# A change to a kernel

A Trainium2 kernel in raw Bass. Each change is traced through the code before it is run; then its result is given, and at the end why.

## The inputs

From the reference program:

~~~python
D_MODEL = 1024
BATCH = 1
SEQ = 512
DEPTH = 1
CHUNK = 64
N_META = 16
Q_BLOCK = 128
D_MIX = D_MODEL
FOX_HEADS = 8
FOX_HEAD_DIM = 64
FOX_WIDTH = FOX_HEADS * FOX_HEAD_DIM
HG_HEADS = 4
HG_EXPAND = 128
HG_HEAD_V = (D_MIX - FOX_WIDTH) // HG_HEADS
HG_K = HG_HEADS * HG_EXPAND
HG_V = HG_HEADS * HG_HEAD_V
D_FF = -(-8 * D_MODEL // (3 * 256)) * 256
EPS = 1e-6
MASK_VALUE = -1e30
LOG_F_MIN = -30.0
IN_SIZES = (FOX_WIDTH, FOX_WIDTH, FOX_WIDTH, FOX_HEADS, HG_K, HG_K, HG_V, HG_V)
IN_COLS = sum(IN_SIZES)
DEPTH_2 = 2
CONV_WIDTH = 3
D_CONV = D_MODEL
N_RET_HEADS = 4
RET_QK_DIM = 256
RET_V_DIM = 512
D_RET_QK = N_RET_HEADS * RET_QK_DIM
D_RET_V = N_RET_HEADS * RET_V_DIM
ROPE_BASE = 10000.0
RMS_EPS = 1e-6
GN_EPS = 1e-5
D_IN = 4 * D_CONV + 2 * D_RET_QK + 2 * D_RET_V + 2 * D_MODEL
_drawn_inputs = setup_inputs
def setup_inputs(seed=0):
    out = dict(first_inputs(seed))
    for name, value in second_inputs(seed + 1).items():
        if name != "x":
            out[name + "_2"] = value
    return out
def setup_inputs(seed=0):
    import zlib
    import numpy as np
    out = dict(_drawn_inputs(seed))
    spreads = {}
    factors = {'hgrn_norm_w': 2.788, 'conv_b_2': 3.374}
    for name, (base, spread) in spreads.items():
        noise = np.random.default_rng([zlib.crc32(name.encode()), seed]).standard_normal(out[name].shape)
        drawn = base * np.exp(spread * noise) if base else spread * noise
        out[name] = __import__('jax').numpy.asarray(drawn.astype(out[name].dtype))
    for name, factor in factors.items():
        out[name] = (out[name] * factor).astype(out[name].dtype)
    return out
~~~

## The kernel

This version passes the check below. Parts that the changes do not touch are left out, as marked.

~~~python
from contextlib import ExitStack
import concourse.bass as bass
from concourse import mybir
F32 = mybir.dt.float32
F32R = mybir.dt.float32r
BF16 = mybir.dt.bfloat16
I32 = mybir.dt.int32
ALU = mybir.AluOpType
ACT = mybir.ActivationFunctionType
AX = mybir.AxisListType
P = 128
D = 1024
KT = D // P
META = 16
SEQ = 512
L = META + SEQ
XT = SEQ // P
FF = 2816
FT = FF // P
HEADS = 4
EPS = 1e-6
GN_EPS = 1e-5
F_MIN = 9.357622968840175e-14
LEVELS = 7
Q_IN, Q_OUT, Q_FF, Q_DOWN, Q_B2 = 0, 7, 9, 20, 26
Q_HEAD, Q_CONV, Q_MERGE, Q_WO, Q_LAYER = 4, 16, 24, 30, 32
QUADS = Q_B2 + 2 * Q_LAYER
A_OUT, A_FF, A_DOWN, A_B2 = 14, 18, 40, 44
A_HEAD, A_CONV, A_MERGE, A_WO, A_LAYER = 10, 40, 56, 68, 72
V_MIX, V_FFN, V_FINAL, V_HNORM, V_LB, V_PRE, V_POST = 0, 8, 16, 24, 25, 29, 45
V_CW, V_CB, V_GN, V_BIAS = 61, 109, 125, 157
V_EPS = V_BIAS + 2 * 4 * Q_LAYER
V_COLS = V_EPS + 2
KEYS = [(0, META)] + [(META + P * i, META + P * (i + 1)) for i in range(XT)]
def build(nc, io):
    with ExitStack() as ctx:
        def sb(name, shape, dt=F32, scope=ctx):
            return scope.enter_context(nc.sbuf_tensor(name, shape, dt))
        def sem(name):
            return ctx.enter_context(nc.semaphore(name))
# ... lines 41 to 49 left out
        sq = sb("sq", [P, 2, L])
        ssum = sb("ssum", [P, L])
        rstd = sb("rstd", [P, L])
        meta2 = sb("meta2", [P, KT, META])
        ea = sb("ea", [P, 2, L])
        mix = ExitStack()
        proj = sb("proj", [P, 28, L], F32, mix)
# ... lines 57 to 65 left out
        gl, sgq, vt = (sb("hg_" + n, [P, L], F32, hg) for n in ("g", "sgq", "vt"))
        vn = sb("hg_vn", [P, 5, P], F32, hg)
# ... lines 68 to 74 left out
        act_carrier = sb("hg_act_carrier", [P, 1], F32, hg)
# ... lines 76 to 112 left out
        rh = sb("rh", [P, 4, L], F32R, ret)
# ... lines 114 to 116 left out
        om = sb("om", [P, 4, META], F32, ret)
        rl = sb("rl", [P, 4, L], F32R, ret)
# ... lines 119 to 128 left out
        ps = ctx.enter_context(nc.psum_tensor("ps", [P, 8, 512], F32))
        raw_full = [sem(f"raw_full{i}") for i in range(4)]
        hi_ready, lo_ready = sem("hi_ready"), sem("lo_ready")
        panel_done = sem("panel_done")
        half_done = sem("half_done")
        acc_free = [sem(f"acc_free{i}") for i in range(2)]
# ... lines 135 to 145 left out
        wff_hi, wff_lo, ff_psum, ff_abs, ff_ln, cum_ready = (sem(n) for n in (
            "wff_hi", "wff_lo", "ff_psum", "ff_abs", "ff_ln", "cum_ready"))
# ... lines 148 to 151 left out
        hg_sig, hg_f, hg_g, hg_vt, hg_vpsum, hg_vn, hg_exp_in, hg_exp_out = (sem("hg_" + n) for n in (
            "sig", "f_ready", "g_ready", "vt_ready", "v_psum", "v_nat", "exp_in", "exp_out"))
# ... lines 154 to 158 left out
        hg_kl, hg_gate = sem("hg_k_ready"), sem("hg_gate_ready")
# ... lines 160 to 163 left out
        osq_ready = sem("osq_ready")
# ... lines 165 to 168 left out
        def full(t):
            return t.rearrange("p (a b) -> p a b", a=2)
        def seq(t):
            return t[:, META:L].rearrange("p (a b) -> p a b", a=2)
        def acc(slot, n=L):
            return ps[:, 2 * slot:2 * slot + 2, 0:n // 2]
        def col(c, width=1):
            return vec[:, bass.ds(c, width)]
        def tile(t, i):
            return t[:, bass.ds(i, 1), :].rearrange("p a b -> p (a b)")
        def scores(b):
            return ps[:, 2 * b:2 * b + 2, :].rearrange("p a b -> p (a b)")[:, 240:240 + L]
        def bias(quad, s):
            return col(4 * quad + (s + V_BIAS - 4 * Q_B2))
# ... lines 183 to 201 left out
        def _(pool):
# ... lines 203 to 221 left out
            def split_low(q, s):
                pool.wait_ge(hi_ready, 4 * q + (s + 1))
                nc.gpsimd.tensor_tensor(wl[:, s % 2, :], raw[:, s, :], wh[:, s % 2, :].bitcast(F32),
                                        ALU.subtract).then_inc(lo_ready, 1)
# ... lines 226 to 230 left out
            for dst, src in zip(staged_sel, (io["sel"][:, 0:4 * P], io["sel"][:, 4 * P:8 * P])):
                pool.dma_start(dst, src).then_inc(fox_loaded, 16)
            pool.dma_start(sq[:, 1, 0:P], io["causal"]).then_inc(fox_loaded, 16)
            with pool.Fori(0, HEADS) as hd:
                for s in range(4):
                    for l in (2 * s, 2 * s + 1):
                        pool.wait_ge(hg_exp_out, (LEVELS + 1) * hd + (l + 1))
                        if l >= 2:
                            pool.wait_ge(hg_s, LEVELS * hd + (l - 1))
                        nc.gpsimd.tensor_tensor(kl[:, l % 2, :], sgq[:, META:L], ek[:, l % 2, :],
                                                ALU.mult).then_inc(hg_kl, 1)
                    split_low(hd + 3 + (s + 2) // 4, (s + 2) % 4)
            for s in (2, 3):
# ... lines 244 to 248 left out
            for dst, name in ((cos, "cos"), (sin, "sin"), (decx, "decx"), (decm, "decm")):
                pool.dma_start(dst[:], io[name]).then_inc(tables_loaded, 16)
            pool.memset(mean_g[:], 1.0 / (4 * P)).then_inc(consts_set, 1)
            with pool.Fori(0, 2) as lay:
# ... lines 253 to 255 left out
                for k in range(4):
                    pool.wait_ge(post_ready, 4 * lay + (k + 1))
                    nc.gpsimd.tensor_tensor(h[:, 2 * k + 1, :], h[:, 2 * k + 1, :], y[:, 2 * k + 1, :],
                                            ALU.add).then_inc(h_odd, 1)
        @block.scalar
        def _(act):
            def split_ahead(quad, s):
                s2 = (s + 2) % 4
                act.wait_ge(raw_full[s2], 16 * quad + 16 * (1 + (s + 2) // 4))
                act.wait_ge(panel_done, 4 * quad + (s + 1))
                nc.scalar.activation(wh[:, s2 % 2, :], raw[:, s2, :], ACT.Copy).then_inc(hi_ready, 1)
            def split_value(index, slot, dst, vindex=None, c0=0):
                act.wait_ge(val_ready, (index if vindex is None else vindex) + 1)
                nc.scalar.activation(dst, val[:, slot, c0:L], ACT.Copy).then_inc(valhi_ready, 1)
            def squares(first, tile0=None):
                for k in range(KT):
                    if tile0 is not None:
                        act.wait_ge((h_even, h_odd)[k % 2], tile0 + (k // 2 + 1))
                    elif k % 2 == 0:
                        act.wait_ge(h_loaded[k // 2], 32 if k == 0 else 16)
                    act.wait_ge(sq_free, first + (k + 1))
                    nc.scalar.activation(sq[:, k % 2, :], h[:, k, :], ACT.Square).then_inc(sq_ready, 1)
            eps, gn_eps = col(V_EPS), col(V_EPS + 1)
            def take_root(nth, eps, c0=0):
                act.wait_ge(meansq_ready, nth + 1)
                view = seq if c0 else full
                nc.scalar.activation(view(rstd[:]), acc(2, L - c0), ACT.Sqrt, bias=eps).then_inc(root_ready, 1)
            squares(0)
            act.wait_ge(small_loaded, 16 * 5)
            nc.scalar.activation(wffh[:], wff_raw, ACT.Copy).then_inc(wff_hi, 1)
            take_root(0, eps)
            for s in range(2):
                act.wait_ge(raw_full[s], 16)
                nc.scalar.activation(wh[:, s, :], raw[:, s, :], ACT.Copy).then_inc(hi_ready, 1)
            for k in range(KT):
                split_value(k, k % 2, uh[:, k, :])
# ... lines 292 to 299 left out
            act.drain()
            nc.scalar.activation(ct, ct, ACT.Ln, bias=1.0).then_inc(ff_ln, 1)
            def evacuate(s, dst):
                nc.scalar.activation(full(dst), acc(s % 2), ACT.Copy).then_inc(acc_free[s % 2], 1)
            with act.Fori(0, 3) as q:
                for s in range(4):
                    split_ahead(q, s)
                    evacuate(s, tile(proj, 4 * q + (12 + s)))
            def head_sigmoids(hd):
                nc.scalar.activation(gl[:], tile(proj, hd + 16), ACT.Sigmoid, scale=-1.0)
                nc.scalar.activation(sgq[:], tile(proj, hd + 12), ACT.Sigmoid).then_inc(hg_sig, 1)
            act.drain()
            head_sigmoids(0)
            with act.Fori(0, HEADS) as hd:
                act.wait_ge(hg_f, hd + 1)
                nc.scalar.activation(gl[:], gl[:], ACT.Ln).then_inc(hg_g, 1)
                act.wait_ge(hg_min, hd + 1)
                nc.scalar.activation(em[:], em[:], ACT.Exp).then_inc(hg_mout, 1)
                for s, first in enumerate((24, 0, 4, 8)):
                    for l in (2 * s, 2 * s + 1):
                        act.wait_ge(hg_exp_in, (LEVELS + 1) * hd + (l + 1))
                        nc.scalar.activation(eq[:, l % 2, :], eq[:, l % 2, :], ACT.Exp)
                        nc.scalar.activation(ek[:, l % 2, :], ek[:, l % 2, :], ACT.Exp).then_inc(hg_exp_out, 1)
                    split_ahead(hd + 3, s)
                    evacuate(s, tile(proj, hd + first))
                act.wait_ge(hg_kl, (LEVELS + 1) * hd + (LEVELS + 1))
                nc.scalar.activation(act_carrier[:], eps, ACT.Copy)
                nc.scalar.activation(ea[:, 0, :], tile(proj, hd + 24), ACT.Sigmoid).then_inc(hg_gate, 1)
                head_sigmoids(hd + 1)
                act.wait_ge(hg_o, hd + 1)
                nc.scalar.activation(sq[:, 0, 0:SEQ], ps[:, 6, :], ACT.Square).then_inc(hg_sq, 1)
                act.wait_ge(hg_ss, hd + 1)
                nc.scalar.activation(rstd[:, 0:SEQ], ps[:, 7, :], ACT.Sqrt, bias=eps).then_inc(hg_root, 1)
            act.wait_ge(val_ready, 8 + HEADS)
            for k in range(HEADS):
                nc.scalar.activation(uh[:, 4 + k, META:L], proj[:, 24 + k, META:L], ACT.Copy)                    .then_inc(valhi_ready, 1)
            with act.Fori(0, 4) as hp:
                for n in range(8):
                    b, i = n % 2, n % 4
                    nk = KEYS[i + 1][1]
                    act.wait_ge(negmax_ready, 8 * hp + (n + 1))
                    act.wait_ge(probsT_psum, 8 * hp + (n + 1))
                    act.wait_ge(heads_ready, 8 * hp + (n + 1))
                    nc.scalar.activation(probs[:, b, 0:nk], scores(b)[:, 0:nk], ACT.Exp,
# ... lines 344 to 353 left out
            with act.Fori(0, 11) as r:
                for s in range(4):
                    split_ahead(r + Q_FF, s)
                    if s % 2 == 0:
                        nc.scalar.activation(seq(ea[:, s // 2, :]), acc(0, SEQ), ACT.Sigmoid).then_inc(sig_ready, 1)
                    else:
                        j = s // 2
# ... lines 361 to 365 left out
            with act.Fori(0, 2) as lay:
# ... lines 367 to 372 left out
                with act.Fori(0, HEADS) as hd:
                    quad = 4 * hd + quad0
                    it = 4 * lay + hd
                    for s in range(4):
                        split_ahead(quad, s)
                        act.wait_ge(ret_used, 8 * it + (s + 1))
                        nc.scalar.activation(full(kq[:, s, :]), acc(s % 2), ACT.Identity,
                                             bias=bias(quad, s)).then_inc(acc_free[s % 2], 1)
                    for s in range(4):
                        split_ahead(quad + 1, s)
                        if s >= 2:
                            act.wait_ge(vt_psum, 4 * it + (s - 1))
                        nc.scalar.activation(full(vraw[:, s % 2, :]), acc(s % 2), ACT.Identity,
                                             bias=bias(quad + 1, s)).then_inc(acc_free[s % 2], 1)
                    for s in range(4):
                        split_ahead(quad + 2, s)
                        nc.scalar.activation(full(zg[s]), acc(s % 2), ACT.Sigmoid,
                                             bias=bias(quad + 2, s)).then_inc(sig_ready, 1)
                        if s == 1:
                            act.wait_ge(v_centred, it + 1)
                            nc.scalar.activation(rvh[0:META, 0, :], rvn[0:META, 0, :], ACT.Copy)
                            nc.scalar.activation(rvh[:, 1:4, :], rvn[:, 1:4, :], ACT.Copy).then_inc(vh_ready, 1)
                            for t, (ka, kb) in enumerate(KEYS[:4]):
                                act.wait_ge(sd_ready, 5 * it + (t + 1))
                                part = (slice(0, kb - ka), t, slice(ka, L))
                                nc.scalar.activation(sdh[part], sd[part], ACT.Copy).then_inc(sh_ready, 1)
                    for s in range(4):
                        split_value(i0 + 4 * hd + (8 + s), s % 2, rh[:, s, :], v0 + 4 * hd + (8 + s))
                        nc.scalar.activation(sq[:, s % 2, 0:META], om[:, s, :], ACT.Square)
                        nc.scalar.activation(sq[:, s % 2, META:L], ps[:, 4 + s, :], ACT.Square).then_inc(osq_ready, 1)
                    for s in range(4):
                        act.wait_ge(half_done, 4 * it + (s + 1))
                        act.wait_ge(ret_used, 8 * it + (2 * s + 1))
                        nc.scalar.activation(full(kq[:, 2 * s % 4, :]), acc(0), ACT.Copy).then_inc(acc_free[0], 1)
                        act.drain().then_inc(ret_ready, 1)
                        split_ahead(quad + 3, s)
                        act.wait_ge(ret_used, 8 * it + (2 * s + 2))
                        nc.scalar.activation(full(kq[:, 2 * s % 4 + 1, :]), acc(1), ACT.Copy).then_inc(acc_free[1], 1)
                        act.drain().then_inc(ret_ready, 1)
                        if s == 0:
                            take_root(6 * lay + hd + 4, gn_eps)
                with act.Fori(0, KT) as j:
                    quad = quad0 + Q_CONV + j
                    for s in range(4):
                        split_ahead(quad, s)
# ... lines 418 to 424 left out
                with act.Fori(0, 2) as r:
                    quad = quad0 + Q_MERGE + 3 * r
                    for n in range(12):
# ... lines 428 to 432 left out
                        if m == 0:
                            nc.scalar.activation(full(dst), acc(n % 2), ACT.Copy).then_inc(acc_free[n % 2], 1)
                        else:
                            nc.scalar.activation(full(dst), acc(n % 2), ACT.Sigmoid,
                                                 bias=bias(quad + n // 4, n % 4)).then_inc(acc_free[n % 2], 1)
                for k in range(KT):
                    act.wait_ge(y_ready, 8 * lay + (k + 3))
                    nc.scalar.activation(uh[:, k, :], y[:, k, :], ACT.Copy).then_inc(valhi_ready, 1)
                with act.Fori(0, 2) as r:
                    for s in range(4):
                        split_ahead(quad0 + Q_WO + r, s)
                        if s == 0:
                            act.wait_ge(vallo_ready, i0 + 40)
                        nc.scalar.activation(full(tile(y, 4 * r + s)), acc(s % 2), ACT.Copy)\
                            .then_inc(acc_free[s % 2], 1)
                take_root(6 * lay + 8, eps)
        @block.vector
        def _(dve):
            v = nc.vector
            def low_part(index, slot, dst, hi, c0=0):
                dve.wait_ge(valhi_ready, index + 1)
                v.tensor_tensor(dst, val[:, slot, c0:L], hi.bitcast(F32), ALU.subtract).then_inc(vallo_ready, 1)
                dve.drain()
            def inv_rms(nth, c0=0):
                dve.wait_ge(root_ready, nth + 2)
                v.reciprocal(rstd[:, c0:L], rstd[:, c0:L])
                dve.drain()
            def add_square(t, c0=0):
                t = t[:, c0:L]
                v.tensor_tensor(sq[:, 0, c0:L], t, t, ALU.mult)
                dve.drain()
                v.tensor_tensor(ssum[:, c0:L], ssum[:, c0:L], sq[:, 0, c0:L], ALU.add)
            def apply_norm(index, nth, src, wcol, c0):
                inv_rms(nth, c0)
                for k in range(KT + 1):
                    if k < KT:
                        v.scalar_tensor_tensor(val[:, k % 2, c0:L], src[:, k, c0:L], wcol(k), rstd[:, c0:L],
                                               ALU.mult, ALU.mult).then_inc(val_ready, 1)
                    if k >= 1:
                        low_part(index + (k - 1), (k - 1) % 2, ul[:, k - 1, c0:L], uh[:, k - 1, c0:L], c0)
# ... lines 473 to 476 left out
            apply_norm(0, 0, h, lambda k: col(V_MIX + k), 0)
            dve.wait_ge(ff_ln, 1)
            v.scalar_tensor_tensor(cz, cz, 0.0, ct, ALU.min, ALU.subtract)
            dve.wait_ge(consts_set, 2)
# ... lines 481 to 502 left out
            def head_start(hd):
                qh, kin = tile(proj, hd + 12), tile(proj, hd + 16)
                dve.wait_ge(hg_sig, hd + 1)
                v.tensor_scalar(kin, gl[:], lb1[:, bass.ds(hd, 1)], None, ALU.mult)
                dve.drain()
                v.tensor_scalar(gl[:], kin, -1.0, 1.0, ALU.mult, ALU.add)
                dve.drain()
                v.tensor_scalar(gl[:], gl[:], F_MIN, None, ALU.max).then_inc(hg_f, 1)
                v.tensor_copy(vt[:], tile(proj, hd + 20)).then_inc(hg_vt, 1)
                v.scalar_tensor_tensor(qh, qh, float(P) ** -0.5, sgq[:], ALU.mult, ALU.mult)
                dve.drain()
                v.tensor_copy(sgq[:], kin)
            head_start(0)
            with dve.Fori(0, HEADS) as hd:
                lev = (LEVELS + 1) * hd
                qh, kin = tile(proj, hd + 12), tile(proj, hd + 16)
                v.memset(amat[:], 0.0)
                dve.wait_ge(hg_vpsum, hd + 1)
                v.tensor_copy(vn[:, 1:5, :], ps[:, 4, :].rearrange("p (a b) -> p a b", a=4))
                v.tensor_copy(vn[0:META, 0, :], ps[0:META, 5, 0:P]).then_inc(hg_vn, 1)
                dve.wait_ge(hg_g, hd + 1)
                v.tensor_tensor_scan(pm[:], ones[:, 0:META], gl[:, 0:META], 0.0, ALU.mult, ALU.add)
                dve.drain()
                v.tensor_tensor(em[:], pm[:, META - 1:META].broadcast_to([P, META]), pm[:],
                                ALU.subtract).then_inc(hg_min, 1)
                def exponents(l):
                    b = l % 2
                    if l == 0:
                        v.tensor_tensor(eq[:, b, :], gl[:, META:L], odd[:], ALU.mult)
                        dve.drain()
                        v.tensor_scalar(ek[:, b, :], eq[:, b, :], -1.0, None, ALU.mult).then_inc(hg_exp_in, 1)
                        return
                    v.tensor_tensor_scan(eq[:, b, :], resets[:, l - 1, :], gl[:, META:L], 0.0, ALU.mult, ALU.add)
                    dve.drain()
                    w = 2 ** l
                    e3 = eq[:, b, :].rearrange("p (n b) -> p n b", b=w)
                    v.tensor_tensor(ek[:, b, :].rearrange("p (n b) -> p n b", b=w),
                                    e3[:, :, w - 1:w].broadcast_to([P, SEQ // w, w]), e3,
                                    ALU.subtract).then_inc(hg_exp_in, 1)
                exponents(0)
                dve.wait_ge(hg_mout, hd + 1)
                v.tensor_tensor(km[:], kin[:, 0:META], em[:], ALU.mult).then_inc(hg_km, 1)
                for l in range(LEVELS + 2):
                    b = l % 2
                    if l <= LEVELS:
                        if l < LEVELS:
                            if l >= 1:
                                dve.drain()
                                dve.wait_ge(hg_kl, lev + l)
                            exponents(l + 1)
                        dve.wait_ge(hg_exp_out, lev + (l + 1))
                        if l >= 2:
                            dve.wait_ge(hg_s, LEVELS * hd + (l - 1))
                        v.tensor_tensor(ql[:, b, :], qh[:, META:L], eq[:, b, :], ALU.mult).then_inc(hg_q, 1)
                    if 1 <= l <= LEVELS:
                        m = l - 1
                        dve.drain()
                        dve.wait_ge(hg_s, LEVELS * hd + l)
                        v.memset(carrier[:, m:m + 1], 0.0)
                        v.copy_predicated(amat.rearrange("p (a b) -> p a b", a=XT),
# ... lines 563 to 575 left out
                dve.drain()
                dve.wait_ge(hg_gate, hd + 1)
                v.tensor_tensor(ea[:, 0, :], tile(proj, hd + 24), ea[:, 0, :], ALU.mult)
                head_start(hd + 1)
# ... lines 580 to 583 left out
                dve.drain()
                v.tensor_tensor(tile(proj, hd + 24)[:, META:L], ot, ea[:, 0, META:L], ALU.mult).then_inc(val_ready, 1)
                dve.drain().then_inc(hg_inv, 1)
            dve.wait_ge(fox_loaded, 48)
# ... lines 588 to 596 left out
            dve.drain()
            def fox_step(hp, n, first=False):
                if n == 0:
                    v.tensor_copy(qs[:], tile(proj, hp))
# ... lines 601 to 652 left out
            with dve.Fori(0, 11) as r:
                for s in range(4):
                    j = s // 2
                    if s % 2 == 0:
                        dve.wait_ge(sig_ready, 2 * r + (j + 1))
                        v.tensor_tensor(seq(gs[:]), acc(0, SEQ), seq(ea[:, j, :]), ALU.mult).then_inc(acc_free[0], 1)
                        dve.drain()
                    else:
                        dve.wait_ge(panel_done, 4 * r + (4 * Q_FF + s + 1))
                        v.tensor_tensor(seq(val[:, j, :]), acc(1, SEQ), seq(gs[:]), ALU.mult).then_inc(acc_free[1], 1)
                        dve.drain().then_inc(val_ready, 1)
                        low_part(2 * r + (24 + j), j, tile(gl_, 2 * r + j), tile(gh, 2 * r + j), META)
            v.memset(ssum[:], 0.0)
            with dve.Fori(0, 2) as r:
                for t in range(4):
                    dve.wait_ge(panel_done, 12 * r + (4 * Q_DOWN + 3 * t + 3))
                    x = seq(tile(h, 4 * r + t))
                    v.tensor_tensor(x, acc(t % 2, SEQ), x, ALU.add).then_inc(acc_free[t % 2], 1)
                    dve.drain()
                    add_square(tile(h, 4 * r + t), c0=META)
# ... lines 673 to 678 left out
            with dve.Fori(0, 2) as lay:
# ... lines 680 to 684 left out
                with dve.Fori(0, HEADS) as hd:
# ... lines 686 to 688 left out
                    for n, dst in enumerate((kr, qr)):
                        dve.wait_ge(acc_free[0], a0 + (n + 2))
                        dve.wait_ge(acc_free[1], a0 + (n + 2))
                        x1, x2 = kq[:, 2 * n, :], kq[:, 2 * n + 1, :]
                        v.tensor_tensor(r1[:], x1, cos[:], ALU.mult)
# ... lines 694 to 699 left out
                        dve.drain()
                        v.tensor_tensor(dst[:, 1, :], r1[:], r2[:], ALU.add).then_inc(rope_ready, 1)
                        dve.drain()
                    def silu(s):
                        dve.wait_ge(sig_ready, 24 * lay + 4 * hd + (22 + s + 1))
                        v.scalar_tensor_tensor(full(zg[s]), acc(s % 2), bias(quad + 2, s), full(zg[s]),
                                               ALU.add, ALU.mult).then_inc(acc_free[s % 2], 1)
                    for j in range(4):
                        dve.wait_ge(vt_psum, 4 * it + (j + 1))
                        v.tensor_copy(rvn[:, 1:5, P * j:P * j + P], ps[:, 4, :].rearrange("p (a b) -> p a b", a=4))
                        v.tensor_copy(rvn[0:META, 0, P * j:P * j + P], ps[0:META, 5, 0:P]).then_inc(vn_ready, 1)
# ... lines 711 to 722 left out
                    silu(1)
                    dve.wait_ge(s_psum, 5 * it + 1)
                    dm = decm[:, bass.ds(hd, 1), :].rearrange("p a b -> p (a b)")
                    v.tensor_tensor(sd[0:META, 0, META:L], ps[0:META, 6, :], dm[:, META:L], ALU.mult)
                    v.tensor_tensor(sd[0:META, 0, 0:META], ps[0:META, 7, 0:META], dm[:, 0:META],
                                    ALU.mult).then_inc(sd_ready, 1)
                    for i in range(XT):
                        w = SEQ - P * i
                        dx = decx[:, bass.ds(hd, 1), :].rearrange("p a b -> p (a b)")
                        dve.wait_ge(s_psum, 5 * it + (i + 2))
                        v.tensor_tensor(sd[:, i + 1, META + P * i:L], ps[:, 4 + i % 2, 0:w], dx[:, 0:w],
                                        ALU.mult).then_inc(sd_ready, 1)
                    dve.drain()
                    dve.wait_ge(vh_ready, it + 1)
                    v.tensor_tensor(rvl[0:META, 0, :], rvn[0:META, 0, :], rvh[0:META, 0, :].bitcast(F32), ALU.subtract)
                    v.tensor_tensor(rvl[:, 1:4, :], rvn[:, 1:4, :], rvh[:, 1:4, :].bitcast(F32), ALU.subtract)
                    for t, (ka, kb) in enumerate(KEYS[:4]):
                        dve.wait_ge(sh_ready, 4 * it + (t + 1))
                        part = (slice(0, kb - ka), t, slice(ka, L))
                        v.tensor_tensor(sdl[part], sd[part], sdh[part].bitcast(F32), ALU.subtract)
                    dve.drain().then_inc(parts_ready, 1)
                    silu(2)
                    silu(3)
                    dve.wait_ge(o_psum_m, it + 1)
                    v.tensor_copy(om[:], ps[:, 7, 0:4 * META].rearrange("p (a b) -> p a b", a=4))\
                        .then_inc(om_ready, 1)
                    dve.drain()
                    for j in range(4):
                        gain = col(16 * lay + 4 * hd + (V_GN + j))
                        v.scalar_tensor_tensor(val[:, j % 2, 0:META], om[:, j, :], gain, zg[j][:, 0:META],
                                               ALU.mult, ALU.mult)
                        dve.wait_ge(o_psum, 4 * it + (j + 1))
                        out = ps[:, 4 + j, :]
                        v.scalar_tensor_tensor(val[:, j % 2, META:L], out, gain, zg[j][:, META:L],
                                               ALU.mult, ALU.mult).then_inc(val_ready, 1)
                        low_part(i0 + 4 * hd + (8 + j), j % 2, rl[:, j, :], rh[:, j, :])
                        if j:
                            dve.wait_ge(osq_ready, 4 * it + (j + 1))
                            v.tensor_tensor(ssum[:], sq[:, 0, :] if j == 1 else ssum[:], sq[:, j % 2, :], ALU.add)
                            dve.drain()
                    dve.drain().then_inc(ssum_ready, 1)
                    inv_rms(6 * lay + hd + 4)
                    for s in range(8):
                        dve.wait_ge(ret_ready, 8 * it + (s + 1))
                        v.tensor_tensor(kq[:, s % 4, :], kq[:, s % 4, :], rstd[:], ALU.mult)
                        dve.drain()
                        v.tensor_tensor(y[:, s, :], y[:, s, :], kq[:, s % 4, :], ALU.add).then_inc(ret_used, 1)
                with dve.Fori(0, KT) as j:
                    quad = quad0 + Q_CONV + j
                    a0 = A_LAYER * lay + 2 * j + (A_B2 + A_CONV)
                    dve.wait_ge(acc_free[0], a0 + 2)
                    dve.wait_ge(panel_done, 4 * quad + 2)
                    v.memset(cu[:, 0:2], 0.0)
                    v.scalar_tensor_tensor(full(cu[:, 2:L + 2]), acc(1), bias(quad, 1), full(eh[:]),
                                           ALU.add, ALU.mult).then_inc(acc_free[1], 1)
                    dve.drain()
                    cw = 24 * lay + j + V_CW
# ... lines 780 to 784 left out
                    dve.drain()
                    dve.wait_ge(panel_done, 4 * quad + 3)
                    v.scalar_tensor_tensor(full(cb_[:]), acc(0), bias(quad, 2), full(c2[:]),
                                           ALU.add, ALU.mult).then_inc(acc_free[0], 1)
                    dve.wait_ge(sig_ready, 24 * lay + j + (22 + 16 + 1))
                    v.scalar_tensor_tensor(full(cs[:]), acc(1), bias(quad, 3), full(ea[:, 1, :]),
                                           ALU.add, ALU.mult).then_inc(acc_free[1], 1)
                    dve.drain()
                    v.tensor_tensor(val[:, 0, :], cs[:], cb_[:], ALU.mult).then_inc(val_ready, 1)
                    low_part(i0 + 24 + j, 0, tile(cl, j), tile(ch, j))
                with dve.Fori(0, 2) as r:
                    a0 = A_LAYER * lay + 6 * r + (A_B2 + A_MERGE)
                    for t in range(4):
                        for n in range(3 * t + 1, 3 * t + 3):
                            dve.wait_ge(acc_free[n % 2], a0 + (n // 2 + 2))
                        yt = tile(y, 4 * r + t)
                        v.tensor_tensor(m1[:], ya[:, t % 2, :], g1[:, t % 2, :], ALU.mult)
                        v.tensor_tensor(m2[:], yt, g2[:, t % 2, :], ALU.mult)
                        dve.drain()
                        v.tensor_tensor(yt, m1[:], m2[:], ALU.add).then_inc(y_ready, 1)
                        dve.drain()
                for k in range(KT):
                    dve.wait_ge(valhi_ready, i0 + (33 + k))
                    v.tensor_tensor(ul[:, k, :], y[:, k, :], uh[:, k, :].bitcast(F32), ALU.subtract)\
                        .then_inc(vallo_ready, 1)
# ... lines 810 to 819 left out
                for k in range(KT + 1):
# ... lines 821 to 824 left out
                    if k % 2:
                        dve.drain()
                        v.tensor_tensor(h[:, k - 1, :], h[:, k - 1, :], y[:, k - 1, :], ALU.add).then_inc(h_even, 1)
                dve.drain()
        @block.tensor
        def _(pe):
# ... lines 831 to 840 left out
            pe.sem_inc(ret_used, 4)
            def product(slot, wslot, xh, xl, k0, k1, rows0, first, last, n, ready=None):
                half = n // 2
                c = L - n
                for k in range(k0, k1):
                    if ready is not None and k - k0 < ready[1]:
                        pe.wait_ge(vallo_ready, ready[0] + (k - k0 + 1))
                    wcol = slice(P * k, P * k + P)
                    for w, x, part in ((wh, xh, 0), (wh, xl, 1), (wl, xh, 2)):
                        for a in range(2):
                            out = mm(ps[:, 2 * slot + a, 0:half], w[:, wslot, wcol],
                                     x(rows0 + k - k0, c + a * half, c + (a + 1) * half),
                                     start=first and k == k0 and part == 0,
                                     stop=last and k == k1 - 1 and part == 2)
                return out
            def xu(t, off=0):
                return lambda k, a, b: t[:, k, a - off:b - off]
            def use_panel(quad, s, a, xh=xu(uh), xl=xu(ul), n=L, ready=None):
                pe.wait_ge(lo_ready, 4 * quad + (s + 1))
                pe.wait_ge(acc_free[s % 2], a + 1)
                product(s % 2, s % 2, xh, xl, 0, KT, 0, True, True, n, ready).then_inc(panel_done, 1)
            def sum_squares(first, nth):
                pe.wait_ge(root_ready, nth + 1)
                half = L // 2
                for k in range(KT):
                    pe.wait_ge(sq_ready, first + (k + 1))
                    for a in range(2):
                        out = mm(ps[:, 4 + a, 0:half], mean_d[:], sq[:, k % 2, a * half:(a + 1) * half],
                                 start=k == 0, stop=k == KT - 1)
                    out.then_inc(sq_free, 1)
                pe.drain().then_inc(meansq_ready, 1)
            def mean_square(sums, nth, weight, n=L):
                pe.wait_ge(root_ready, nth + 1)
                pe.wait_ge(ssum_ready, sums + 1)
                half, c = n // 2, L - n
                for a in range(2):
                    out = mm(ps[:, 4 + a, 0:half], weight[:], ssum[:, c + a * half:c + (a + 1) * half],
                             start=True, stop=True)
                out.then_inc(meansq_ready, 1)
            def transposes(src, done, blocks=KEYS):
                for n, (a, b) in enumerate(blocks):
                    dst = ps[0:b - a, 5, 0:P] if b - a == META else ps[:, 4, P * (n - 1):P * n]
                    out = nc.tensor.transpose(dst, src[:, a:b], ident[:])
                out.then_inc(done, 1)
            pe.wait_ge(consts_set, 1)
            sum_squares(0, 0)
            pe.wait_ge(consts_set, 2)
            pe.wait_ge(small_loaded, 16 * 5)
            pe.wait_ge(wff_lo, 1)
            pe.wait_ge(root_ready, 2)
            for k in range(KT):
                pe.wait_ge(vallo_ready, k + 1)
                for w, x, part in ((wffh, uh, 0), (wffh, ul, 1), (wffl, uh, 2)):
                    for a in range(2):
                        out = mm(ps[0:8, 4 + a, 0:L // 2], w[:, 8 * k:8 * k + 8], x[:, k, a * (L // 2):(a + 1) * (L // 2)],
                                 start=k == 0 and part == 0, stop=k == KT - 1 and part == 2)
            out.then_inc(ff_psum, 1)
            with pe.Fori(0, 3) as q:
                for s in range(4):
                    use_panel(q, s, 2 * q + s // 2)
            with pe.Fori(0, HEADS) as hd:
                last = LEVELS % 2
                def level_scores(l):
                    b = l % 2
                    pe.wait_ge(hg_kl, (LEVELS + 1) * hd + (l + 1))
                    pe.wait_ge(hg_q, (LEVELS + 1) * hd + (l + 1))
                    if l >= 2:
                        pe.wait_ge(hg_pred, LEVELS * hd + (l - 1))
                    for i in range(XT):
                        out = mm(ps[:, 6 + b, P * i:P * i + P], kl[:, b, P * i:P * i + P],
                                 ql[:, b, P * i:P * i + P], start=True, stop=True)
                    out.then_inc(hg_s, 1)
                for s in range(3):
                    use_panel(hd + 3, s, 2 * hd + (6 + s // 2))
                    if s == 0:
                        pe.wait_ge(hg_vt, hd + 1)
                        pe.wait_ge(ff_ln, 1)
                        transposes(vt[:], hg_vpsum)
                        pe.wait_ge(hg_inv, hd + 1)
                    level_scores(2 * s)
                    level_scores(2 * s + 1)
                level_scores(LEVELS - 1)
                pe.wait_ge(hg_kl, (LEVELS + 1) * hd + (LEVELS + 1))
                pe.wait_ge(hg_km, hd + 1)
                pe.wait_ge(hg_vn, hd + 1)
                nc.tensor.transpose(ps[0:META, 5, 0:P], km[:], ident[:])
                for i in range(XT - 1):
                    out = nc.tensor.transpose(ps[:, 4, P * i:P * i + P], kl[:, last, P * i:P * i + P], ident[:])
                out.then_inc(hg_kpsum, 1)
                pe.wait_ge(lo_ready, 4 * hd + 16)
                pe.wait_ge(acc_free[1], 2 * hd + 8)
                product(1, 1, xu(uh), xu(ul), 0, 3, 0, True, False, L)
                pe.wait_ge(hg_kn, hd + 1)
# ... lines 934 to 936 left out
                out.then_inc(hg_upsum, 1)
                product(1, 1, xu(uh), xu(ul), 3, KT, 3, False, True, L).then_inc(panel_done, 1)
                pe.wait_ge(hg_pred, LEVELS * hd + LEVELS)
                pe.wait_ge(hg_state, hd + 1)
                pe.wait_ge(hg_q, (LEVELS + 1) * hd + (LEVELS + 1))
                for i in range(XT):
                    dst = ps[:, 6, P * i:P * i + P]
# ... lines 944 to 946 left out
                pe.wait_ge(hg_sq, hd + 1)
                mm(ps[:, 7, :], mean_h[:], sq[:, 0, 0:SEQ], start=True, stop=True).then_inc(hg_ss, 1)
            pe.wait_ge(acc_free[1], A_OUT + 1)
            for j in range(4):
# ... lines 951 to 955 left out
            pe.wait_ge(acc_free[0], A_OUT + 1)
            def fox_step(hp, n, first=False):
                if n < 8:
                    b, i, e = n % 2, n % 4, n // 4
# ... lines 960 to 1013 left out
            with pe.Fori(0, 2) as r:
                for n in range(12):
# ... lines 1016 to 1019 left out
                    product(t % 2, n % 2, xu(gh, META), xu(gl_, META), 0, KT if third < 2 else FT - 2 * KT,
                            KT * third, third == 0, third == 2, SEQ,
                            (24 + KT * third, KT) if t == 0 else None).then_inc(panel_done, 1)
            mean_square(1, 2, mean_d, SEQ)
            pe.wait_ge(consts_set, 3)
            with pe.Fori(0, 2) as lay:
# ... lines 1026 to 1028 left out
                with pe.Fori(0, HEADS) as hd:
# ... lines 1030 to 1034 left out
                    def v_transposes(j):
                        pe.wait_ge(acc_free[j % 2], a0 + (2 + j // 2 + 2))
                        if j:
                            pe.wait_ge(vn_ready, 4 * it + j)
                        else:
                            pe.wait_ge(root_ready, 6 * lay + hd + 5)
                        transposes(vraw[:, j % 2, :], vt_psum)
# ... lines 1042 to 1047 left out
                    use_panel(quad + 2, 1, a0 + 4)
                    pe.wait_ge(rope_ready, 2 * it + 2)
                    for j, (ka, kb) in enumerate(KEYS):
                        if j == 1:
                            pe.wait_ge(vn_ready, 4 * it + 4)
                        if j >= 3:
                            pe.wait_ge(sd_ready, 5 * it + (j - 1))
                        bank = 6 if j == 0 else 4 + (j - 1) % 2
                        qa = META if j == 0 else ka
# ... lines 1057 to 1065 left out
                    use_panel(quad + 2, 3, a0 + 5)
                    pe.wait_ge(parts_ready, it + 1)
                    def parts(t, rows, j, qa, qb):
                        w = slice(P * j, P * j + P)
                        return ((rvh[0:rows, t, w], sdh[0:rows, t, qa:qb]), (rvh[0:rows, t, w], sdl[0:rows, t, qa:qb]),
                                (rvl[0:rows, t, w], sdh[0:rows, t, qa:qb]))
                    for j in range(4):
                        for n, (a, b) in enumerate(parts(0, META, j, 0, META)):
                            out = mm(ps[:, 7, META * j:META * (j + 1)], a, b, start=n == 0, stop=n == 2)
                    out.then_inc(o_psum_m, 1)
                    for j in range(4):
                        if j == 3:
                            pe.wait_ge(om_ready, it + 1)
                        for t, (ka, kb) in enumerate(KEYS[:4]):
                            qa = max(ka, META)
                            for n, (a, b) in enumerate(parts(t, kb - ka, j, qa, L)):
                                mm(ps[:, 4 + j, qa - META:SEQ], a, b, start=t == 0 and n == 0, stop=False)
                        ka = KEYS[4][0]
                        mm(ps[:, 4 + j, ka - META:SEQ], rvn[:, 4, P * j:P * j + P], sd[:, 4, ka:L],
                           start=False, stop=True).then_inc(o_psum, 1)
                    for s in range(4):
                        pe.wait_ge(lo_ready, 4 * quad + (12 + s + 1))
                        pe.wait_ge(acc_free[0], a0 + (6 + s + 1))
                        product(0, s % 2, xu(rh), xu(rl), 0, 4, 0, True, True, L,
                                (i0 + 4 * hd + 8, 4) if s == 0 else None).then_inc(half_done, 1)
                        pe.wait_ge(acc_free[1], a0 + (6 + s + 1))
                        product(1, s % 2, xu(rh), xu(rl), 4, 8, 0, True, True, L).then_inc(panel_done, 1)
                        if s == 0:
                            mean_square(5 * lay + hd + 2, 6 * lay + hd + 4, mean_g)
                with pe.Fori(0, KT) as j:
                    for s in range(4):
                        use_panel(quad0 + Q_CONV + j, s, A_LAYER * lay + 2 * j + (A_B2 + A_CONV + s // 2))
                with pe.Fori(0, 2) as r:
                    for n in range(12):
                        a = A_LAYER * lay + 6 * r + (A_B2 + A_MERGE + n // 2)
                        x = (xu(ch), xu(cl)) if n % 3 == 0 else (xu(uh), xu(ul))
                        use_panel(quad0 + Q_MERGE + 3 * r + n // 4, n % 4, a, *x,
                                  ready=(i0 + 24, KT) if n == 0 else None)
                with pe.Fori(0, 2) as r:
                    for s in range(4):
                        use_panel(quad0 + Q_WO + r, s, A_LAYER * lay + 2 * r + (A_B2 + A_WO + s // 2),
                                  ready=(i0 + 32, KT) if s == 0 else None)
                mean_square(5 * lay + 6, 6 * lay + 8, mean_d)
def panels(w):
    import numpy as np
    k, n = w.shape
    out = np.zeros((n // P, P, KT, P), np.float32)
    out[:, :, :k // P] = w.reshape(k // P, P, n // P, P).transpose(2, 1, 0, 3)
    return out
# ... lines 1115 to 1129 left out
        for hd in range(HEADS):
# ... lines 1131 to 1142 left out
    def put(c, x):
        x = np.asarray(x).reshape(-1, P)
        v[:, c:c + len(x)] = x.T
# ... lines 1146 to 1158 left out
        for hd in range(HEADS):
# ... lines 1160 to 1187 left out
def kernel(**inputs):
# ... lines 1189 to 1192 left out
    def feature_major(a):
        return np.ascontiguousarray(a.reshape(-1, KT, P).transpose(2, 1, 0))
# ... lines 1195 to 1203 left out
    io = {n: nc.dram_tensor("in_" + n, a.shape, mybir.dt.from_np(a.dtype), kind="ExternalInput").ap()
          for n, a in arrays.items()}
    io["out"] = nc.dram_tensor("out", (P, KT, SEQ), F32, kind="ExternalOutput").ap()
# ... lines 1207 to 1210 left out
~~~

## The check

Each version is built for the chip and then run in the instruction-level simulator with its race detector on. The run must end, and the outputs must be finite and agree with the reference within bounds. A version can fail by a data race, a semaphore race, a deadlock, NaN or inf, wrong values, a read of memory that it has not written, or a refusal by the build. The simulator fills memory that was never written with NaN and refuses most reads of bytes that still belong to an earlier tile. The race detector takes semaphore waits and drains, with what follows from them, as order. Queue order serves between TensorE's matmuls and transposes, except in the row-tile case below; on another engine it does not order a compute instruction's write after an earlier compute instruction's read, whatever the distance. It also counts as data races, when nothing orders them, two engines on one PSUM bank and 32-partition quadrant, reads included; two matmuls from different row tiles of one tiling mode into one bank and quadrant; and two Pool instructions in which different Q7 cores both read or both write the same 16 partitions, the cores being counted from each operand's start partition. A wait on an engine's compute instruction covers its earlier compute instructions. Most reads of SBUF or PSUM bytes last written under another tensor's name are refused, padding included.

## Change 1, to the kernel above

~~~diff
--- before.py
+++ after.py
@@ -320,12 +320,13 @@
                         act.wait_ge(hg_exp_in, (LEVELS + 1) * hd + (l + 1))
                         nc.scalar.activation(eq[:, l % 2, :], eq[:, l % 2, :], ACT.Exp)
                         nc.scalar.activation(ek[:, l % 2, :], ek[:, l % 2, :], ACT.Exp).then_inc(hg_exp_out, 1)
+                    if s == 3:
+                        act.wait_ge(hg_kl, (LEVELS + 1) * hd + (LEVELS + 1))
+                        nc.scalar.activation(act_carrier[:], eps, ACT.Copy)
+                        nc.scalar.activation(ea[:, 0, :], tile(proj, hd + 24), ACT.Sigmoid).then_inc(hg_gate, 1)
+                        head_sigmoids(hd + 1)
                     split_ahead(hd + 3, s)
                     evacuate(s, tile(proj, hd + first))
-                act.wait_ge(hg_kl, (LEVELS + 1) * hd + (LEVELS + 1))
-                nc.scalar.activation(act_carrier[:], eps, ACT.Copy)
-                nc.scalar.activation(ea[:, 0, :], tile(proj, hd + 24), ACT.Sigmoid).then_inc(hg_gate, 1)
-                head_sigmoids(hd + 1)
                 act.wait_ge(hg_o, hd + 1)
                 nc.scalar.activation(sq[:, 0, 0:SEQ], ps[:, 6, :], ACT.Square).then_inc(hg_sq, 1)
                 act.wait_ge(hg_ss, hd + 1)
@@ -398,8 +399,9 @@
                                 nc.scalar.activation(sdh[part], sd[part], ACT.Copy).then_inc(sh_ready, 1)
                     for s in range(4):
                         split_value(i0 + 4 * hd + (8 + s), s % 2, rh[:, s, :], v0 + 4 * hd + (8 + s))
-                        nc.scalar.activation(sq[:, s % 2, 0:META], om[:, s, :], ACT.Square)
-                        nc.scalar.activation(sq[:, s % 2, META:L], ps[:, 4 + s, :], ACT.Square).then_inc(osq_ready, 1)
+                        dst = sq[:, s % 2, :] if s else ssum
+                        nc.scalar.activation(dst[:, 0:META], om[:, s, :], ACT.Square)
+                        nc.scalar.activation(dst[:, META:L], ps[:, 4 + s, :], ACT.Square).then_inc(osq_ready, 1)
                     for s in range(4):
                         act.wait_ge(half_done, 4 * it + (s + 1))
                         act.wait_ge(ret_used, 8 * it + (2 * s + 1))
@@ -517,9 +519,6 @@
                 lev = (LEVELS + 1) * hd
                 qh, kin = tile(proj, hd + 12), tile(proj, hd + 16)
                 v.memset(amat[:], 0.0)
-                dve.wait_ge(hg_vpsum, hd + 1)
-                v.tensor_copy(vn[:, 1:5, :], ps[:, 4, :].rearrange("p (a b) -> p a b", a=4))
-                v.tensor_copy(vn[0:META, 0, :], ps[0:META, 5, 0:P]).then_inc(hg_vn, 1)
                 dve.wait_ge(hg_g, hd + 1)
                 v.tensor_tensor_scan(pm[:], ones[:, 0:META], gl[:, 0:META], 0.0, ALU.mult, ALU.add)
                 dve.drain()
@@ -542,6 +541,9 @@
                 exponents(0)
                 dve.wait_ge(hg_mout, hd + 1)
                 v.tensor_tensor(km[:], kin[:, 0:META], em[:], ALU.mult).then_inc(hg_km, 1)
+                dve.wait_ge(hg_vpsum, hd + 1)
+                v.tensor_copy(vn[:, 1:5, :], ps[:, 4, :].rearrange("p (a b) -> p a b", a=4))
+                v.tensor_copy(vn[0:META, 0, :], ps[0:META, 5, 0:P]).then_inc(hg_vn, 1)
                 for l in range(LEVELS + 2):
                     b = l % 2
                     if l <= LEVELS:
@@ -746,6 +748,9 @@
                     dve.wait_ge(o_psum_m, it + 1)
                     v.tensor_copy(om[:], ps[:, 7, 0:4 * META].rearrange("p (a b) -> p a b", a=4))\
                         .then_inc(om_ready, 1)
+                    def add_tile(j):
+                        dve.wait_ge(osq_ready, 4 * it + (j + 1))
+                        v.tensor_tensor(ssum[:], ssum[:], sq[:, j % 2, :], ALU.add)
                     dve.drain()
                     for j in range(4):
                         gain = col(16 * lay + 4 * hd + (V_GN + j))
@@ -755,11 +760,10 @@
                         out = ps[:, 4 + j, :]
                         v.scalar_tensor_tensor(val[:, j % 2, META:L], out, gain, zg[j][:, META:L],
                                                ALU.mult, ALU.mult).then_inc(val_ready, 1)
+                        if j >= 2:
+                            add_tile(j - 1)
                         low_part(i0 + 4 * hd + (8 + j), j % 2, rl[:, j, :], rh[:, j, :])
-                        if j:
-                            dve.wait_ge(osq_ready, 4 * it + (j + 1))
-                            v.tensor_tensor(ssum[:], sq[:, 0, :] if j == 1 else ssum[:], sq[:, j % 2, :], ALU.add)
-                            dve.drain()
+                    add_tile(3)
                     dve.drain().then_inc(ssum_ready, 1)
                     inv_rms(6 * lay + hd + 4)
                     for s in range(8):
@@ -898,8 +902,10 @@
             with pe.Fori(0, 3) as q:
                 for s in range(4):
                     use_panel(q, s, 2 * q + s // 2)
+            pe.wait_ge(ff_ln, 1)
             with pe.Fori(0, HEADS) as hd:
                 last = LEVELS % 2
+                pe.wait_ge(hg_vt, hd + 1)
                 def level_scores(l):
                     b = l % 2
                     pe.wait_ge(hg_kl, (LEVELS + 1) * hd + (l + 1))
@@ -910,12 +916,10 @@
                         out = mm(ps[:, 6 + b, P * i:P * i + P], kl[:, b, P * i:P * i + P],
                                  ql[:, b, P * i:P * i + P], start=True, stop=True)
                     out.then_inc(hg_s, 1)
+                transposes(vt[:], hg_vpsum)
                 for s in range(3):
                     use_panel(hd + 3, s, 2 * hd + (6 + s // 2))
                     if s == 0:
-                        pe.wait_ge(hg_vt, hd + 1)
-                        pe.wait_ge(ff_ln, 1)
-                        transposes(vt[:], hg_vpsum)
                         pe.wait_ge(hg_inv, hd + 1)
                     level_scores(2 * s)
                     level_scores(2 * s + 1)
@@ -1086,10 +1090,17 @@
                     for s in range(4):
                         pe.wait_ge(lo_ready, 4 * quad + (12 + s + 1))
                         pe.wait_ge(acc_free[0], a0 + (6 + s + 1))
-                        product(0, s % 2, xu(rh), xu(rl), 0, 4, 0, True, True, L,
-                                (i0 + 4 * hd + 8, 4) if s == 0 else None).then_inc(half_done, 1)
-                        pe.wait_ge(acc_free[1], a0 + (6 + s + 1))
-                        product(1, s % 2, xu(rh), xu(rl), 4, 8, 0, True, True, L).then_inc(panel_done, 1)
+                        if s == 0:
+                            product(0, 0, xu(rh), xu(rl), 0, 3, 0, True, False, L, (i0 + 4 * hd + 8, 3))
+                            pe.wait_ge(acc_free[1], a0 + 7)
+                            product(1, 0, xu(rh), xu(rl), 4, 7, 0, True, False, L)
+                            product(0, 0, xu(rh), xu(rl), 3, 4, 3, False, True, L,
+                                    (i0 + 4 * hd + 11, 1)).then_inc(half_done, 1)
+                            product(1, 0, xu(rh), xu(rl), 7, 8, 3, False, True, L).then_inc(panel_done, 1)
+                        else:
+                            product(0, s % 2, xu(rh), xu(rl), 0, 4, 0, True, True, L).then_inc(half_done, 1)
+                            pe.wait_ge(acc_free[1], a0 + (6 + s + 1))
+                            product(1, s % 2, xu(rh), xu(rl), 4, 8, 0, True, True, L).then_inc(panel_done, 1)
                         if s == 0:
                             mean_square(5 * lay + hd + 2, 6 * lay + hd + 4, mean_g)
                 with pe.Fori(0, KT) as j:
~~~

### Trace

1. The hunks in order.
 - ACT, HGRN loop: the `hg_kl` wait, carrier, gate sigmoid into `ea[:, 0, :]` and `head_sigmoids(hd + 1)` (`gl`, `sgq`) move ahead of `split_ahead(hd + 3, 3)` and `evacuate(3)`.
 - ACT, retention: tile 0's square goes to `ssum`, not `sq[:, 0, :]`.
 - DVE: the `hg_vpsum` wait and two `vn` copies (banks 4, 5) move below the `km` product.
 - DVE, retention: `add_tile` replaces the inline sum and its drain; tiles 1, 2, 3 are added.
 - PE: `hg_vt` wait and `transposes` move ahead of panel 0; `ff_ln` wait moves before the loop.
 - PE: panel s = 0 of the output product is split by k and interleaved over slots 0 and 1.

2. Can ACT's earlier wait for `hg_kl >= 8*hd + 8` block for ever? Level 7 on Pool needs `hg_exp_out` 8*hd+8, which ACT has issued, and `hg_s` 7*hd+6, which is `level_scores(5)`. Before level 6, Pool does `split_low(hd + 4, 0)`, needing `hi_ready` 4*(hd+4)+1; that comes from ACT's `split_ahead(hd + 3, 2)`, already passed. PE reaches `level_scores(5)` after panel 2, whose `acc_free[0] >= 2*hd + 8` is met by `evacuate(0)` (seed and three quads give 7 at hd = 0, then 8). `split_low(hd + 4, 1)` needs the delayed split, but follows level 7. PE's fourth panel needs `lo_ready` 4*hd+16, from `split_ahead(hd + 3, 1)`. No cycle.

3. Does the moved sigmoid read `tile(proj, hd + 24)` safely? ACT wrote it in `evacuate(0)` with no drain between. The increment of `acc_free[0]` is waited for by PE's panel 2, whose `panel_done` 4*hd+15 ACT awaits in `split_ahead(hd + 3, 2)`. That chain orders the write before the read.

4. Are the overwritten buffers free? `gl` is last read by `exponents(7)`, and ACT has waited for `hg_exp_in` 8*hd+8, on a later DVE instruction. `sgq` is read by Pool through level 7, covered by `hg_kl` 8*hd+8. `ea[:, 0, :]` was last read by DVE's final product of the previous head, followed by a drain and then by this head's `hg_exp_in`. `evacuate(3)` now follows and writes proj 8+hd, while the sigmoids read 13+hd and 17+hd; at hd = 3 it writes 11 and they read 16 and 20. Nothing overlaps.

5. PE's transposes at the loop top use banks 4 and 5. At hd = 0, ff used them: `ff_ln` 1 is awaited, and `hg_vt` 1 comes from `head_start(0)`, after DVE's earlier instructions. For hd ≥ 1, `hg_vt` hd+1 is incremented in the previous head's `head_start(hd + 1)`, after DVE's PSUM reads of that head's key transposes and state; PE also awaited `hg_kn` and `hg_state` there. The later `hg_inv` wait guards banks 6 and 7, and still precedes `level_scores(0)`; the old transposes stood ahead of it too, and their order rested on `hg_vt` as it does now.

6. Can PE's `hg_vt` wait at the top deadlock? At hd = 0 DVE needs `hg_sig` 1, after ACT's three quads, all of whose panels PE has issued. For hd = 1, `head_start(1)` needs `hg_gate` 1 and `hg_sig` 2 from ACT in head 0, before ACT even waits for `hg_o`; nothing there needs panel 0 of quad 4. The source proj tile hd+20 is from the first three quads. The last head, 3, is the same. It closes.

7. What did the removed early `hg_vpsum` wait order? Between the old and new place DVE writes `pm`, `em`, `eq[:, 0]`, `ek[:, 0]`, `km`. `ek[:, 0]` was last read by Pool level 6: `hg_gate` of the previous head follows ACT's wait for `hg_kl` +8. `km` was read by PE's transpose; ACT's `hg_o` wait covers it, ACT's later `hg_g` reaches DVE through its wait before `pm`. Pool's new `kl` writes hang on `hg_exp_out`, which follows that same ACT wait for `hg_o`, covering the old `kl` transposes. The loop's `ql` writes remain after the `hg_vpsum` wait.

8. Are the delayed `vn` copies still before PE reuses banks 4 and 5? PE waits for `hg_vn` hd+1 ahead of the `km` transpose, and `level_scores(0)` needs `hg_q`, after the copies in DVE order. DVE's next `vt` write in `head_start(hd + 1)` comes after its `hg_vpsum` wait. No circular wait: the transposes need only `hg_vt`.

9. Who else holds `ssum` when ACT writes it? The last reader is PE's `mean_square` of the previous head; its `meansq_ready` is awaited by ACT in `take_root(6 * lay + hd + 4, gn_eps)`. Across layers `take_root(6 * lay + 8, eps)` does the same. For the very first, the FF mean's root precedes the layer's norm; the exact `take_root(2)` line is left out, but DVE's normalisation needs that root before `val_ready` can reach ACT. All columns 0:16 and 16:528 are written before `osq_ready` 4*it+1.

10. The sum by hand, it = 0. j = 2: DVE increments `val_ready`, then waits for `osq_ready` 2 and adds `sq[:, 1]` to `ssum`; `low_part` ends with `dve.drain()`. j = 3: waits 3, adds `sq[:, 0]`, drain. After the loop: waits 4, adds `sq[:, 1]`, drain with `ssum_ready`. So all four squares are summed and each read of `ssum` is ordered after the previous write, the first by the `osq_ready` wait and the later ones by a drain.

11. May ACT's tile 3 overwrite `sq[:, 1]` under `add_tile(1)`? ACT's s = 3 first awaits `val_ready` of j = 3, which is a DVE instruction after `add_tile(1)` and a drain. Tile 2 in `sq[:, 0]` has no reader left from this head, since tile 0 went to `ssum`. Each `osq_ready` wait needs only `val_ready` already issued (2 at j = 2, 3 at j = 3, 4 at the end), so no deadlock. ACT's read of bank 4+s still follows DVE's read of that bank.

12. The split product: slot 0 takes k = 0..2 with rows 0..2 and awaits `vallo_ready` i0+4*hd+9..11; slot 1 takes k = 4..6, rows 0..2; slot 0 then takes k = 3, row 3, awaiting i0+4*hd+12; slot 1 takes k = 7, row 3. `start` is set only at k = 0 and k = 4, `stop` at k = 3 and k = 7. Is it harmful that two groups are open? They lie in banks 0, 1 and 2, 3; the Trainium skill's PSUM page limits a start's clearing to its own bank and quadrants. `acc_free[1] >= a0 + 7` comes earlier, but the `silu(3)` that meets it precedes the om copy and all low parts on DVE. Counts of `half_done` and `panel_done` stay one each; ACT reads banks 0, 1 only after `half_done`.

13. PE's `mean_square` then writes banks 4 and 5 after `ssum_ready`, which follows `osq_ready` 4 and so every ACT square. Operands keep their dtypes, no tensor is added, and `ssum` takes plain ScalarE SBUF writes.

14. The riskiest new access is ACT's write into `ssum`, closed by `take_root`'s wait on `meansq_ready`; next is the proj read of step 3, closed by `panel_done`. No fault was found; the forecast is a pass.

Verdict before the run: it passes the check (chance of passing: 88 in 100).

### Result

The version passed the check.

## Why change 1 passed

A near version failed with a data race:

~~~text
RaceCondition: Single-core race (core 0)
WRITE(sq) without proper synchronization with prior op READ(sq) which is DVE instruction #724, but this WRITE is only synchronized with DVE instructions through #723.
Prior Instruction I-2943 : DVE TensorTensor wait:S[osq_ready]>=R[DVE_tmp_2755] out=[dt.float32@ssum_set:[[528, 128], [1, 528]]] in=[dt.float32@sq_set:[[1056, 128], [1, 528]], dt.float32@sq_set+528:[[1056, 128], [1, 528]]] op=AluOpType.add 
Current Instruction I-1205 : ACT Activation out=[dt.float32@sq_set:[[1056, 128], [1, 16]]] in=[dt.float32@om_set+32:[[64, 128], [1, 16]], 0, 1, 0] func=ActivationFunctionType.Square 
~~~

From that version to this one:

~~~diff
--- before.py
+++ after.py
@@ -400,6 +400,7 @@
                     for s in range(4):
                         split_value(i0 + 4 * hd + (8 + s), s % 2, rh[:, s, :], v0 + 4 * hd + (8 + s))
-                        nc.scalar.activation(sq[:, s % 2, 0:META], om[:, s, :], ACT.Square)
-                        nc.scalar.activation(sq[:, s % 2, META:L], ps[:, 4 + s, :], ACT.Square).then_inc(osq_ready, 1)
+                        dst = sq[:, s % 2, :] if s else ssum
+                        nc.scalar.activation(dst[:, 0:META], om[:, s, :], ACT.Square)
+                        nc.scalar.activation(dst[:, META:L], ps[:, 4 + s, :], ACT.Square).then_inc(osq_ready, 1)
                     for s in range(4):
                         act.wait_ge(half_done, 4 * it + (s + 1))
@@ -750,5 +751,5 @@
                     def add_tile(j):
                         dve.wait_ge(osq_ready, 4 * it + (j + 1))
-                        v.tensor_tensor(ssum[:], sq[:, 0, :] if j == 1 else ssum[:], sq[:, j % 2, :], ALU.add)
+                        v.tensor_tensor(ssum[:], ssum[:], sq[:, j % 2, :], ALU.add)
                     dve.drain()
                     for j in range(4):
~~~

The place that could most easily have broken is the reuse of `sq[:, 0, :]`. `add_tile(1)` is now issued at j = 2, just after the DVE instruction that increments `val_ready`. ACT's tile 2 square waits, through `split_value`, for that increment, which covers nothing later on DVE.

In the near version `add_tile(1)` still read `sq[:, 0, :]` and `sq[:, 1, :]`. The message names that pair: DVE #724 reads both halves, while the ACT write to `sq_set`, with input `om_set+32` (tile 2, as 2 × 16 = 32), is ordered only through #723. #723 is likely the `val_ready` product.

Here `dst = sq[:, s % 2, :] if s else ssum` sends tile 0 to `ssum`, and `add_tile` reads only `ssum` and `sq[:, j % 2, :]`. So `add_tile(1)` reads half 1, which ACT overwrites at s = 3, after the `val_ready` of j = 3, a DVE instruction later than the add. The rule is the check's: a wait on an engine's compute instruction covers that instruction and its earlier compute instructions, and so not an add that DVE issues after it.

In the kernel before the change, the inline add at j = 1 preceded the `val_ready` of j = 2. The new ACT write into `ssum` follows PE's read through `take_root`'s wait on `meansq_ready`.

The trace in hindsight. Step 11 decided it: it saw that tile 2 in `sq[:, 0]` "has no reader left from this head, since tile 0 went to `ssum`", and that tile 3 waits for the `val_ready` of j = 3, after `add_tile(1)`. Step 14 ranked the `ssum` write as riskiest, although the near version's run shows the tighter place was `sq[:, 0]`, already closed in step 11.

Steps 5 and 7 rested partly on left-out lines, for DVE's PSUM reads and the increment of `hg_o`; step 9 said openly that the `take_root(2)` line is left out. The pass settles these doubts for the simulator's check only; a chip run is not run.

To carry over. When a consumer's add is moved behind the increment that frees the producer's next slot, check which buffer half that next write hits and whether the moved add still reads it.
